# A change to a kernel

A Trainium2 kernel in Tile. Each change is traced through the code before it is run; then its result is given, and at the end why.

## The inputs

From the reference program:

~~~python
D_MODEL = 2048
BATCH = 1
SEQ = 256
DEPTH = 1
HEAD_DIM = 128
NSA_HEADS = 8
NSA_KV_HEADS = 2
NSA_GROUP = NSA_HEADS // NSA_KV_HEADS
CMP_BLOCK = 32
CMP_STRIDE = 16
CMP_HIDDEN = 256
SEL_BLOCK = 64
SEL_TOP = 8
WINDOW = 512
MLA_HEADS = 8
MLA_Q_RANK = 384
MLA_KV_RANK = 256
MLA_NOPE_DIM = 128
MLA_ROPE_DIM = 64
MLA_V_DIM = 128
ROPE_THETA = 10000.0
D_FF = 5632
Q_BLOCK = 128
EPS = 1e-6
NEG = -1e30
FORCE_SCORE = 1e4
NSA_WIDTH = NSA_HEADS * HEAD_DIM
MLA_WIDTH = MLA_HEADS * MLA_V_DIM
MIX_WIDTH = NSA_WIDTH + MLA_WIDTH
NSA_KV_WIDTH = NSA_KV_HEADS * HEAD_DIM
MLA_QK_DIM = MLA_NOPE_DIM + MLA_ROPE_DIM
IN_SPLITS = (NSA_WIDTH,) + (NSA_KV_WIDTH,) * 6 + (NSA_HEADS * 3, MLA_Q_RANK, MLA_KV_RANK, MLA_ROPE_DIM)
IN_DIM = sum(IN_SPLITS)
kernel_name = "hybrid_nsa_mla_macaron_layer"
~~~

The reference program's inputs, by name, type and shape:

~~~text
x: float32 [1, 256, 2048]
ffn1_norm: float32 [1, 2048]
ffn1_w_gate: float32 [1, 2048, 5632]
ffn1_w_up: float32 [1, 2048, 5632]
ffn1_w_down: float32 [1, 5632, 2048]
mix_norm: float32 [1, 2048]
w_in: float32 [1, 2048, 3288]
nsa_q_norm: float32 [1, 128]
nsa_k_norm: float32 [1, 3, 128]
nsa_cmp_pos_k: float32 [1, 32, 128]
nsa_cmp_w1_k: float32 [1, 4096, 256]
nsa_cmp_w2_k: float32 [1, 256, 128]
nsa_cmp_pos_v: float32 [1, 32, 128]
nsa_cmp_w1_v: float32 [1, 4096, 256]
nsa_cmp_w2_v: float32 [1, 256, 128]
mla_q_a_norm: float32 [1, 384]
mla_w_uq: float32 [1, 384, 1536]
mla_kv_a_norm: float32 [1, 256]
mla_w_ukv: float32 [1, 256, 2048]
mla_q_norm: float32 [1, 192]
mla_k_norm: float32 [1, 192]
out_norm_nsa: float32 [1, 1024]
out_norm_mla: float32 [1, 1024]
w_out: float32 [1, 2048, 2048]
ffn2_norm: float32 [1, 2048]
ffn2_w_gate: float32 [1, 2048, 5632]
ffn2_w_up: float32 [1, 2048, 5632]
ffn2_w_down: float32 [1, 5632, 2048]
~~~

## The kernel

This version passes the check below. Parts that the changes do not touch are left out, as marked.

~~~python
from contextlib import ExitStack
import numpy as np
import concourse.bass as bass
from concourse import mybir
F32 = mybir.dt.float32
F32R = mybir.dt.float32r
I32 = mybir.dt.int32
AF = mybir.ActivationFunctionType
ALU = mybir.AluOpType
PSUM = bass.MemoryType.PSUM
P = 128
T = 256
D = 2048
C = D // P
FF = 5632
NF = FF // P
CHS = (4, 6, 6, 6, 6, 6, 6, 4)
FROM = [sum(CHS[:k]) for k in range(len(CHS))]
LAST = len(CHS) - 1
NG = 4
EPS = 1e-6
BIG = -1e30
RAW, SPLIT = 4, 4
BANKS = {"acc": (0, 1, 2, 3), "s": (4, 5), "t": (6, 7), "m": (0, 1, 2, 3, 4, 5, 6), "u": (7,)}
NEVER = 1e9
TOKENS = "0g1c"
WEAVE = "abababab"
MERGE = [(m[0], int(m[1:])) for m in "q0 q1 k0 k1 p0 q2 p1 k2 p2 q3 p3 k3 p4 p5 p6 p7 p8 p9 p10 p11 p12 p13 p14 p15".split()]
PACE = 3.0
FINE = (1, 3, 5)
G_FFN1, G_MIX, G_FFN2 = 0, 16, 32
G_ONSA, G_OMLA, G_CKV, G_CQ = 48, 56, 64, 66
G_NQ, G_NK, G_MQ, G_MK = 69, 70, 73, 74
NPAR = 75
def _layout(inp):
    f = {k: np.asarray(v)[0] for k, v in inp.items()}
    o = {}
    def cols(v, n):
        return v.reshape(n, P).T
    o["x"] = f["x"].T.reshape(C, P, T).transpose(1, 0, 2)
    o["xt"] = f["x"].reshape(2, P, NG, 512).transpose(2, 1, 0, 3)
    o["par"] = np.concatenate(
        [cols(f["ffn1_norm"], 16), cols(f["mix_norm"], 16), cols(f["ffn2_norm"], 16),
# ... lines 44 to 47 left out
    for n in ("ffn1", "ffn2"):
        w = np.stack([f[f"{n}_w_gate"][:, :2 * P], f[f"{n}_w_up"][:, :2 * P]], axis=1)
        o[f"{n}_first"] = w.reshape(4, 4, P, 2, 2, P).transpose(0, 2, 1, 4, 3, 5).reshape(4, P, 4 * 4 * P)
        for m in ("gate", "up"):
            w = f[f"{n}_w_{m}"]
            o[f"{n}_{m}"] = w.reshape(C, P, NF, P).transpose(2, 1, 0, 3).reshape(NF, P, C * P)
        w = f[f"{n}_w_down"]
        b = w[:FROM[LAST] * P].reshape(FROM[LAST] // 2, 2, P, NG // 2, 2, 512)
        b = np.stack([b[:, 0, :, :, 1], b[:, 1, :, :, 0], b[:, 1, :, :, 1], b[:, 0, :, :, 0]], axis=2)
        o[f"{n}_down"] = b.transpose(0, 3, 1, 2, 4).reshape(FROM[LAST] // 2, NG // 2, P, 2048)
        b = w[FROM[LAST] * P:].reshape(CHS[LAST] // 2, 2, P, NG, 512)
        o[f"{n}_rest"] = b.transpose(0, 3, 2, 1, 4).reshape(CHS[LAST] // 2, NG, P, 1024)
    w = f["w_in"]
    def rows4(lo, hi):
        return w[:, lo:hi].reshape(4, 4, P, hi - lo).transpose(0, 2, 1, 3).reshape(4, P, 4 * (hi - lo))
# ... lines 63 to 73 left out
    o["w_ukv"] = f["mla_w_ukv"].reshape(2, P, 4, 512).transpose(2, 1, 0, 3).reshape(4, P, 2 * 512)
    o["w_out"] = f["w_out"].reshape(2, 2, 4, P, NG, 512).transpose(0, 4, 1, 3, 2, 5).reshape(2, NG, 2, P, 4 * 512)
    o["ident"] = np.eye(P, dtype=np.float32)
    o["fold"] = np.concatenate([np.eye(64), np.eye(64)]).astype(np.float32)
# ... lines 78 to 94 left out
    o["rot"] = np.concatenate([cs, cs], axis=2).reshape(2, P, 2, 64).transpose(1, 2, 0, 3)
    return {k: np.ascontiguousarray(v) for k, v in o.items()}
def _emit(tc, a, out):
    with ExitStack() as es:
        es.enter_context(tc.manual_schedule())
        _Layer(tc, a, out, es).run()
class _Engine:
    def __init__(self, layer, eng, cost, scalar=0.0):
        self.layer, self.eng, self.cost, self.scalar, self.clk = layer, eng, cost, scalar, 0.0
    def __getattr__(self, name):
        f = getattr(self.eng, name)
        def call(*args, **kw):
            r = f(*args, **kw)
            aps = [x for x in args if isinstance(x, bass.AP)]
            ins = aps[1:] + [v for k, v in kw.items() if k not in ("out", "accum_out") and isinstance(v, bass.AP)]
            out = kw["out"] if "out" in kw else aps[0]
            n = 1
# ... lines 112 to 127 left out
class _Layer:
    def __init__(self, tc, a, out, es):
        self.tc, self.nc, self.a, self.out = tc, tc.nc, a, out
        self.es = es
        self.cp = es.enter_context(tc.tile_pool(name="cp", bufs=1))
        self.wp = es.enter_context(tc.tile_pool(name="wp", bufs=1))
        self.sp = es.enter_context(tc.tile_pool(name="sp", bufs=1))
        self.ps = es.enter_context(tc.tile_pool(name="ps", bufs=1, space=PSUM))
# ... lines 136 to 141 left out
        self.V = _Engine(self, tc.nc.vector, lambda name, n: 0.07 + n * 0.00104, 0.06)
        self.G = _Engine(self, tc.nc.gpsimd, lambda name, n: 0.155 + n * (0.0004 if name == "memset" else 0.0021))
    def span(self, ap):
        step, lo = ap.ap[0][0], ap.offset
        lo = lo % step if step else lo
        return lo, lo + sum(s * (n - 1) for s, n in ap.ap[1:]) + 1
    def wrote(self, ap, t):
        d = self.times.setdefault(ap.tensor.name, {})
        d[self.span(ap)] = t
    def when(self, ap):
        lo, hi = self.span(ap)
        return max((t for (a, b), t in self.times.get(ap.tensor.name, {}).items() if a < hi and lo < b), default=0.0)
    def mark(self, key, *aps):
        self.ev[key] = max([self.pe.clk] + [self.when(x) for x in aps])
    def at(self, *keys):
        return lambda: max(self.ev.get(k, NEVER) for k in keys)
    def fresh(self, *aps):
        return max(self.when(x) for x in aps)
    def spawn(self, gen, rank=0):
        n = sum(t[2] < rank + (rank > 0) for t in self.side)
        self.side.insert(n, [0.0, gen, rank])
    def weave(self, order, **streams):
        for c in order:
            to = self.n_used + 2
            while self.n_used < to:
                yield next(streams[c])
        for g in streams.values():
            yield from g
    def go(self, dense, until=None):
        dense, hold = list(dense), 0.0
        def due(w):
            return w() if callable(w) else w
        def step(gen):
            w = next(gen, StopIteration)
            return 0.0 if w is None else w
        while dense or (self.side if until is None else until not in self.ev):
            now = self.pe.clk
            while self.half and self.when(self.half[0][1]) <= now:
                self.finish()
            while self.arrived() <= now:
                self.ahead()
            for t in self.side:
                if due(t[0]) <= now and (t[2] < 2 or self.V.clk <= now + PACE):
                    t[0] = step(t[1])
                    if t[0] is StopIteration:
                        self.side.remove(t)
                    break
            else:
                if dense and due(hold) <= now:
                    hold = step(dense[0])
                    if hold is StopIteration:
                        dense.pop(0)
                        hold = 0.0
                else:
                    self.pe.clk = min([max(due(t[0]), self.V.clk - PACE if t[2] > 1 else 0.0) for t in self.side] + ([due(hold)] if dense else [])
                                      + [self.when(x[1]) for x in self.half[:1]] + [self.arrived()])
                    assert self.pe.clk < NEVER, "nothing can go on"
    def bank(self, tag="t"):
        b = BANKS[tag][self.turns.get(tag, 0) % len(BANKS[tag])]
        self.turns[tag] = self.turns.get(tag, 0) + 1
        t = self.ps.tile([P, 512], F32, name=f"ps_{tag}", tag=f"b{b}", bufs=1)
        self.used[b] = t.tensor.name
        return t
    def leave(self, *banks):
        self.free.update(x.tensor.name for x in banks)
    def slot(self, tag="t", n=1):
        def when():
            i = self.turns.get(tag, 0)
            u = [self.used[b] for b in (BANKS[tag][(i + j) % len(BANKS[tag])] for j in range(n)) if b in self.used]
            return max([self.seen.get(x, 0.0) if x in self.free else NEVER for x in u], default=0.0)
        return when
    def mm(self, out, l, r, start, stop):
        n = 1
        for s in r.shape[1:]:
            n *= s
        self.pe_time((1 if r.dtype == F32R and n >= 256 else 4) * n, l, r, out)
        self.nc.tensor.matmul(out, l, r, start=start, stop=stop)
    def pe_time(self, cols, l, r, out):
        pe = self.pe
        pe.clk = max(pe.clk, self.when(l), self.when(r))
        tick = int(pe.clk / 3.413)
        if tick != self.tick[0]:
            self.tick = [tick, 0, tick == self.tick[0] + 1 and self.tick[1] >= 3060]
        self.tick[1] += cols
        pe.clk += cols / (2400 if self.tick[2] else 1200) + 0.0025
        self.wrote(out, pe.clk + 0.25)
    def turn(self, out, src, ident=None):
        self.pe_time(256, src, src, out)
        self.nc.tensor.transpose(out, src, self.ident if ident is None else ident)
    def mm3(self, out, L, R, start, stop):
        self.mm(out, L[0], R[0], start, False)
        self.mm(out, L[0], R[1], False, False)
        self.mm(out, L[1], R[0], False, stop)
    def mm2(self, out, L, R, start, stop):
        self.mm(out, L[0], R, start, False)
        self.mm(out[:, 0], L[1], R[:, 0], False, stop)
    def split(self, hi, lo, src, gain=None):
        if gain is None:
            self.S.copy(hi, src)
            self.V.tensor_sub(lo, src, hi.bitcast(F32))
        else:
            self.S.activation(hi, src, AF.Copy, scale=gain)
            self.V.scalar_tensor_tensor(lo, src, gain, hi.bitcast(F32), op0=ALU.mult, op1=ALU.subtract)
    def rsqrt(self, y, x, tag, scale, add):
        V, G = self.V, self.G
        v, w, t = (self.sp.tile(list(y.shape), F32, name=f"nw_{n}", tag=f"nw_{n}{tag}") for n in "vwt")
        v, w, t = (z[:y.shape[0]] for z in (v, w, t))
        V.tensor_scalar(v, x, scale, add, op0=ALU.mult, op1=ALU.add)
        V.tensor_scalar(w, x, -0.5 * scale, -0.5 * add, op0=ALU.mult, op1=ALU.add)
        V.tensor_scalar(y.bitcast(I32), v.bitcast(I32), 1, None, op0=ALU.logical_shift_right)
# ... lines 252 to 259 left out
        G.tensor_mul(v, v, t)
        G.tensor_scalar(v, v, 1.875, None, op0=ALU.add)
        G.tensor_mul(y, y, v)
    def plan(self):
        seq, way = [], 1
        for k, n in enumerate(CHS):
            gs = [("G", k, i, q) for i in range(0 if k else 2, n) for q in range(4)]
            if not k:
                seq += [("F", 0, 0, 0)] + gs
                continue
            ds = [("D", k - 1, g, j) for g in range(2)[::way] for j in range(CHS[k - 1] // 2)]
            way = -way
            for i, d in enumerate(ds):
                a, b = (len(gs) * x // len(ds) for x in (i, i + 1))
                if n >= len(ds):
                    a, b = (x // 4 * 4 for x in (a, b))
                seq.append(d)
                seq += gs[a:b]
        seq += [("L", LAST, g, q) for g in range(NG) for q in range(CHS[LAST] // 2)]
        return seq
    def weights(self):
        a = self.a
        seq, parts, at = [], [], {}
        def part(key, src, lo, n, kind=None):
            if key not in at:
                at[key] = len(seq)
                seq.append(src)
            parts.append([at[key], lo, n, False, kind])
        def tile(key, src, sizes):
            for i, n in enumerate(sizes):
                part(key, src, sum(sizes[:i]), n)
        def ffn(n):
            for what, k, i, q in self.plan():
                if what == "F":
                    for r in range(4):
                        tile((n, what, r), a[f"{n}_first"][r], [1024, 1024] if parts else [512, 512, 1024])
                elif what == "G":
                    i += FROM[k]
                    part((n, what, i, q // 2), a[f"{n}_{('gate', 'up')[q // 2]}"][i], q % 2 * 1024, 1024)
                elif what == "D":
                    src = a[f"{n}_down"][FROM[k] // 2 + q, i]
                    for kind, (lo, w) in enumerate(((0, 1024), (1024, 1024), (0, 1024), (1024, 512))):
                        part((n, what, k, i, q), src, lo, w, kind)
                else:
                    part((n, what, i, q), a[f"{n}_rest"][q, i], 0, 1024)
        def rows(x, w):
            for i in range(4):
                tile((x.tensor.name, w, i, len(seq)), x[i], [2 * w, 2 * w])
        ffn("ffn1")
        for i in range(0, 4, 2):
            for half in range(2):
                for j in range(2):
                    part(("cmp", i + j), a["w_cmp"][i + j], half * 1024, 1024)
        for x, y in (("w_sel", "w1k"), ("w_win", "w1v")):
            for n, c in enumerate(WEAVE):
                i = WEAVE[:n].count(c)
                tile((x, c, i), a[x if c == "a" else y][i], [1024, 1024])
        for m in TOKENS:
            rows(*{"c": (a["w_ckv"], 320), "g": (a["w_gcq"], 408), "0": (a["w_q"][0], 512), "1": (a["w_q"][1], 512)}[m])
        for m, i in MERGE:
            src, sizes = {"q": (a["w_uq"][i % 4], [768, 384]), "k": (a["w_ukv"][i % 4], [1024]),
                          "p": (a["w_out"][i // 8, i // 2 % 4, i % 2], [1024, 1024])}[m]
            tile(("merge", m, i), src, sizes)
        ffn("ffn2")
        self.seq = seq
        for r in range(len(seq)):
            [p for p in parts if p[0] == r][-1][3] = True
        self.width = [max(p[1] + p[2] for p in parts if p[0] == r) for r in range(len(seq))]
        self.sums = {}
        self.parts = [tuple(p) for p in parts]
        self.raw, self.done, self.before, self.half = {}, {}, {}, []
        self.n_load = self.n_split = self.n_used = 0
    def fetch(self, out, src, free=0.0):
        self.nc.sync.dma_start(out, src)
        n = 1
        for x in out.shape:
            n *= x
        self.dma = max(self.dma, max(free, self.pe.clk) + 1.5) + n * 4 / 360e3
        self.wrote(out, self.dma + 0.1)
    def place(self):
        t = self.raw[self.n_load] = self.wp.tile([P, 2048], F32, name="raw", tag="raw", bufs=RAW)
        self.n_load += 1
        return t
    def load(self, free=0.0):
        if self.n_load < len(self.seq):
            n = self.n_load
            self.fetch(self.place()[:, :self.width[n]], self.seq[n], free)
    def arrived(self):
        if self.n_split >= min(self.n_used + SPLIT, len(self.parts)):
            return NEVER
        if self.parts[self.n_split][0] not in self.raw:
            return NEVER
        return self.when(self.source(self.n_split))
    def coming(self):
        return self.parts[self.n_used][2]
    def source(self, i):
        r, lo, n, _, kind = self.parts[i]
        return (self.sums if kind in (2, 3) else self.raw)[r][:, lo:lo + n]
    def ahead(self):
        r, lo, n, last, kind = self.parts[self.n_split]
        if self.n_split in self.before:
            self.before.pop(self.n_split)()
        if kind == 0:
            b = self.raw[r].rearrange("p (a n) -> p a n", n=512)
            self.sums[r] = self.ap.tile([P, 1536], F32, name="tsum", tag="tsum")
            t = self.sums[r].rearrange("p (a n) -> p a n", n=512)
            self.V.tensor_add(t[:, 0], b[:, 0], b[:, 3])
            self.V.tensor_add(b[:, 3], b[:, 1], b[:, 3])
            self.V.tensor_add(t[:, 1], t[:, 0], b[:, 1])
            self.V.tensor_add(t[:, 2], t[:, 1], b[:, 2])
        hi_t = self.wp.tile([P, 1024], F32R, name="w_hi", tag="w_hi", bufs=SPLIT)
        lo_t = self.wp.tile([P, 1024], F32R, name="w_lo", tag="w_lo", bufs=SPLIT)
        hi, lw, raw = hi_t[:, :n], lo_t[:, :n], self.source(self.n_split)
        self.S.copy(hi, raw)
        self.done[self.n_split] = (hi, lw)
        self.half.append((self.n_split, hi, lw, raw, last))
        self.n_split += 1
    def finish(self):
        _, hi, lw, raw, last = self.half.pop(0)
        self.V.tensor_sub(lw, raw, hi.bitcast(F32))
        if last:
            self.load(self.V.clk)
    def take(self, inner):
        while self.n_split <= self.n_used:
            self.ahead()
        while self.half and self.half[0][0] <= self.n_used:
            self.finish()
        w = self.done.pop(self.n_used)
        return [t.rearrange("p (k n) -> p k n", n=inner) for t in w]
    def norm_chunk(self, h, c, gain):
        self.split(h[:, c, 0], h[:, c, 1], self.xT[c], self.par[:, gain + c:gain + c + 1])
        self.mark(("h", gain, c), h[:, c])
    def columns(self, g):
        return self.x[:, :, g * 512:g * 512 + 512]
    def norm_group(self, h, g, gain, ssq):
        x = self.columns(g)
        yield self.fresh(x)
        for i in range(0, 4, 2):
            yield self.slot()
            pt = self.bank().rearrange("p (c t) -> p c t", c=2)
            for c in range(2):
                for tb in range(2):
# ... lines 402 to 408 left out
        for tb in range(2):
            junk = self.sp.tile([P, 512], F32, name="junk", tag="junk")
            self.S.activation(junk, x[:, tb], AF.Square, accum_out=ssq[:, tb, g:g + 1])
        self.mark(("sq", g), ssq)
    def add_square(self, ssq, x):
        first = self.sum_of is not ssq
        self.sum_of = ssq
        self.n_sum = 1 if first else self.n_sum + 1
        s = ssq if first else self.ap.tile([P, T], F32, name="sqp", tag="sqp")
        self.G.tensor_mul(s, x, x)
        if not first:
            self.G.tensor_add(ssq, ssq, s)
        if self.n_sum == C:
            self.mark("sum", ssq)
    def scratch(self):
        yield lambda: 0.0 if self.n_sq < 2 else NEVER
        self.n_sq += 1
        return self.ap.tile([P, T], F32, name="sq", tag="sq", bufs=2)
    def token_norm(self, ssq, n, key):
        yield self.fresh(ssq)
        yield self.slot()
        p = self.bank()
        for tb in range(2):
            self.mm(p[:, tb:tb + 1], ssq[:, tb * P:tb * P + P], self.ones, True, True)
        rc = self.cp.tile([P, 2], F32, name="rc", tag="rc" + key)
        self.rsqrt(rc, p[:, 0:2], "b", 1.0 / n, EPS)
        self.leave(p)
        return rc
    def spread(self, key, ssq):
        if key == "f1":
            yield self.at("sum")
            self.rc = yield from self.token_norm(ssq, D, key)
        else:
            yield self.at(*(("sq", g) for g in range(NG)))
            for g in range(NG):
                self.ev.pop(("sq", g))
            yield self.fresh(ssq)
            self.rc = self.cp.tile([P, 2], F32, name="rc", tag="rc" + key)
            s = self.sp.tile([P, 2], F32, name="ss", tag="ss")
# ... lines 448 to 450 left out
        yield self.slot()
        p = self.bank()
        for tb in range(2):
            self.turn(p[:, tb * P:tb * P + P], self.rc[:, tb:tb + 1].to_broadcast([P, P]))
        r = self.ap.tile([P, T], F32, name="rb", tag="rb")
        self.S.copy(r, p[:, :T])
        self.leave(p)
        self.rb = r
        self.rq = self.cp.tile([P, 2], F32, name="rq", tag="rq")
        self.V.tensor_scalar(self.rq, self.rc, 0.25, None, op0=ALU.mult)
        self.mark("rb" + key)
    def new_h(self):
        return self.cp.tile([P, C, 2, T], F32R, name="h", tag="h")
    def new_ssq(self):
        return self.cp.tile([P, 2, NG], F32, name="ssg", tag="ssg")
    def ffn(self, ap, h, ssq, after, first):
        key, gain = ("f1", G_FFN1) if first else ("f2", G_FFN2)
        V, S = self.V, self.S
        self.ap = ap
        raw, acts, kept = {}, {}, {}
        def swish(banks, pg, pu, k, i):
            n, (j, m) = FROM[k] + i, divmod(i, 2)
            yield self.at("rb" + key, *([("act", key, n - 1)] if n else []))
            yield self.fresh(pg, pu)
            g, t = (ap.tile([P, T], F32, name=f"ff_{x}", tag=f"ff_{x}", bufs=2) for x in "gt")
            V.tensor_mul(g, pg, self.rb)
            S.activation(t, g, AF.Tanh, scale=0.5)
            yield self.fresh(t)
            V.scalar_tensor_tensor(g, t, 1.0, g, op0=ALU.add, op1=ALU.mult)
            if m == 0:
                if n:
                    yield self.at(("pair", key, n // 2 - 1))
                raw[j] = ap.tile([P, 8, P], F32, name="asum", tag="asum")
            r = raw[j]
            if k == LAST:
                dst = r[:, 2 * m:2 * m + 2]
            else:
                dst = r[:, 0:3:2] if m else r[:, 1:8:6]
            V.tensor_mul(dst, g.rearrange("p (a t) -> p a t", a=2), pu.rearrange("p (a t) -> p a t", a=2))
            self.leave(*banks)
            self.mark(("act", key, n), dst)
            if not m:
                return
            yield self.fresh(r)
            if k == LAST:
                f, r = acts[k][:, j, :, :4], r[:, :4]
            else:
                f = acts[k][:, j]
                V.tensor_sub(r[:, 3:5], r[:, 7:8].to_broadcast([P, 2, P]), r[:, 1:3])
                V.tensor_sub(r[:, 5], r[:, 1], r[:, 4])
                V.tensor_sub(r[:, 6], r[:, 0], r[:, 5])
                r = r[:, :7]
                yield self.fresh(r)
            S.copy(f[:, 0], r)
            yield self.fresh(f[:, 0])
            V.tensor_sub(f[:, 1], r, f[:, 0].bitcast(F32))
            self.mark(("form", key, k, j), f)
            self.mark(("pair", key, n // 2))
        def squares():
            ssq = ap.tile([P, T], F32, name="ssq", tag="ssq")
            for c in range(C):
                yield self.fresh(self.xT[c])
                self.add_square(ssq, self.xT[c])
            yield lambda: self.when(ssq) + 3.0
            yield from self.spread(key, ssq)
        self.spawn(squares() if first else self.spread(key, ssq))
        def room(g):
            if g not in kept:
                kept[g] = ap.tile([P, 7, 512], F32, name=f"sum{g}", tag=f"sum{g}")
            return kept[g]
        def halves(x):
            return x.rearrange("p (a n) -> p a n", a=2)
        def turnover(banks, k, g, first):
            out = room(g)
            for b, x in enumerate(banks):
                yield self.fresh(x)
                if first:
                    S.copy(out[:, b], x)
                else:
                    V.tensor_add(out[:, b], x, out[:, b])
                self.leave(x)
            self.mark(("kept", key, g), out)
            if k == LAST - 1:
                self.spawn(combine(g))
        def combine(g):
            s = room(g)
            x = self.x[:, :, g * 1024:g * 1024 + 1024].rearrange("p t (a n) -> p t a n", a=2)
            yield self.fresh(s)
            if first:
                yield self.at(("x", 2 * g), ("x", 2 * g + 1))
            V.tensor_sub(s[:, 4], s[:, 4], s[:, 0])
            yield
            V.tensor_add(s[:, 5], s[:, 5], s[:, 4])
            yield
            V.tensor_sub(s[:, 6], s[:, 6], s[:, 5])
            yield
            V.tensor_add(s[:, 4:6], s[:, 4:6], s[:, 3:4].to_broadcast([P, 2, 512]))
            yield
            V.tensor_add(s[:, 1], s[:, 0], s[:, 1])
            yield
            V.tensor_add(s[:, 0], s[:, 4], s[:, 2])
            yield
            for tb in range(2):
                V.scalar_tensor_tensor(x[:, tb], s[:, 5 * tb:5 * tb + 2], self.rq[:, tb:tb + 1], x[:, tb], op0=ALU.mult, op1=ALU.add)
                yield
            self.mark(("sum", key, g))
        def added(ps, g):
            x = self.columns(g)
            yield self.fresh(*ps)
            for tb in range(2):
                V.scalar_tensor_tensor(x[:, tb], ps[tb], self.rq[:, tb:tb + 1], x[:, tb], op0=ALU.mult, op1=ALU.add)
            self.leave(*ps)
            yield from after(g)
        def dense():
            plan = self.plan()
            ds = [x[1:3] for x in plan if x[0] == "D" and x[3] == 0]
            nxt = {a: b for a, b in zip(ds, ds[1:])}
            was = {b: a for a, b in zip(ds, ds[1:])}
            began = {next(d for d, e in zip(ds, ds[1:]) if d[1] == g and e[1] != g) for g in range(2)}
            banks, p = None, None
            for what, k, i, q in plan:
                if what == "F" or (what, i, q) == ("G", 0, 0):
                    acts[k] = ap.tile([P, 3, 2, 7, P], F32R, name="act", tag="act", bufs=2)
                if what == "F":
                    yield self.slot("acc", 4)
                    pb = [self.bank("acc")[:, :T] for _ in range(4)]
                    c = 0
                    while c < C:
                        yield self.at(*(("h", gain, x) for x in range(c, c + self.coming() // 512)))
                        w = self.take(P)
                        for j in range(w[0].shape[1] // 4):
                            for b in range(4):
                                self.mm3(pb[b], [x[:, 4 * j + b] for x in w], (h[:, c, 0], h[:, c, 1]), c == 0, c == C - 1)
                            c += 1
                            if j + 1 < w[0].shape[1] // 4:
                                yield
                        self.n_used += 1
                        yield
                    for b in range(2):
                        self.spawn(swish(pb[2 * b:2 * b + 2], pb[2 * b], pb[2 * b + 1], 0, b))
                elif what == "G":
                    if q == 0:
                        yield self.slot("u" if k else "s", 1)
                        p = self.bank("u" if k else "s")
                    m, half = divmod(q, 2)
                    w = self.take(P)
                    for c in range(8):
                        cc = half * 8 + c
                        self.mm3(halves(p)[:, m], [x[:, c] for x in w], (h[:, cc, 0], h[:, cc, 1]), cc == 0, cc == C - 1)
                        if c in FINE:
                            yield
                    self.n_used += 1
                    yield
                    if q == 3:
                        self.spawn(swish([p], halves(p)[:, 0], halves(p)[:, 1], k, i))
                elif what == "D":
                    if first and k == 0 and q == 0:
                        for g in (2 * i, 2 * i + 1):
                            self.fetch(self.columns(g), self.a["xt"][g])
                            self.mark(("x", g), self.columns(g))
                    new = q == 0 and (k == 0 or was[k, i][1] != i)
                    if new:
                        yield self.slot("m", 7)
                        banks = [self.bank("m") for _ in range(7)]
                    yield self.at(("form", key, k, q))
                    f = acts[k][:, q]
                    to = nxt.get((k, i))
                    end = q == CHS[k] // 2 - 1 and (to is None or to[1] != i)
                    for sums in (((1, 0), (6, 2)), ((0, 1), (3, 5)), ((4, 3), (5, 4)), ((2, 6),)):
                        w = self.take(512)
                        for j, (l, o) in enumerate(sums):
                            self.mm3(banks[o], (f[:, 0, l], f[:, 1, l]), [x[:, j] for x in w], new, end)
                        self.n_used += 1
                        yield
                    if end:
                        self.spawn(turnover(banks, k, i, (k, i) in began))
                else:
                    if q == 0:
                        yield self.at(("sum", key, i // 2))
                        yield self.slot("acc", 2)
                        p = [self.bank("acc"), self.bank("acc")]
                    w = self.take(512)
                    yield self.at(("form", key, k, q))
                    f = acts[k][:, q]
                    for j in range(2):
                        for tb in range(2):
                            self.mm3(p[tb], (f[:, 0, 2 * j + tb], f[:, 1, 2 * j + tb]), (w[0][:, j], w[1][:, j]),
                                     q + j == 0, q + 1 == CHS[k] // 2 and j == 1)
                            if tb + j < 2:
                                yield
                    self.n_used += 1
                    yield
                    if q + 1 == CHS[k] // 2:
                        self.spawn(added(p, i))
        self.go([dense()], "rb" + key if first else None)
    def mix(self, h, ssq, after):
        sp, a = self.sp, self.a
        V, S, G = self.V, self.S, self.G
        par = self.par
        mm, turn = self.mm, self.turn
        with self.tc.tile_pool(name="mx", bufs=1) as mx, ExitStack() as early, ExitStack() as lately:
            self.ap = mx
            pool = [mx, early.enter_context(self.tc.tile_pool(name="ea", bufs=1))]
            def const(name, shape, where=0):
                t = pool[where].tile(shape, F32, name=name, tag=name)
                self.fetch(t, a[name])
                return t
            def tile(shape, name, tag=None, bufs=1, dt=F32):
                return pool[0].tile(shape, dt, name=name, tag=tag or name, bufs=bufs)
            def brief(shape, name, tag=None, bufs=1, dt=F32):
                return pool[1].tile(shape, dt, name=name, tag=tag or name, bufs=bufs)
            def dot(out, x, n):
                junk = sp.tile([P, 512], F32, name="junk", tag="junk")[:x.shape[0]]
                V.tensor_tensor_reduce(out=junk[:, :n], in0=x, in1=x, scale=1.0, scalar=0.0,
                                       op0=ALU.mult, op1=ALU.add, accum_out=out)
# ... lines 666 to 686 left out
            def tokens(n, then):
                yield self.slot("acc", 2)
                p = [self.bank("acc"), self.bank("acc")]
                for q in range(8):
                    w = self.take(n)
# ... lines 692 to 700 left out
                    yield
                self.spawn(then(p))
            def cmp_in():
                for i in range(0, 4, 2):
                    p = []
                    for half in range(2):
                        for j in range(2):
                            if half == 0:
                                yield self.slot("acc", 1)
                                p.append(self.bank("acc").rearrange("p (a t) -> p a t", a=2))
                            yield self.at(*(("h", G_MIX, half * 8 + x) for x in range(8)))
                            w = self.take(P)
# ... lines 713 to 718 left out
                            if i + half + j == 0:
                                self.spawn(self.spread("m", ssq))
                            if half:
                                self.spawn(cmp_evict(i + j, p[j]))
                            yield
            def cmp_evict(i, p):
                yield self.at("rbm")
                t = yield from self.scratch()
                S.copy(t, p[:, 1])
                yield self.fresh(t)
                V.tensor_add(t, p[:, 0], t)
                self.leave(p)
                V.tensor_mul(ct[:, i], t, self.rb)
                self.n_sq -= 1
                self.mark(f"ct{i}")
            b = tile([P, 32, 2, 2, 32], "bsp", "mha", dt=F32R)
            blocks = b.rearrange("p j a g n -> p j (a g n)")
            def clear():
                yield self.at("rbm")
                G.memset(b.bitcast(F32), 0.0)
                self.mark("zero", b)
            self.spawn(clear())
            def windows(kv):
                yield self.at(f"ct{2 * kv}", f"ct{2 * kv + 1}", "zero")
                f = brief([P, 2, 32, 15], "blk", bufs=2)
                for g in range(2):
                    row = ct[:, 2 * kv + g]
                    win = bass.AP(tensor=row.tensor, offset=row.offset, ap=[row.ap[0], [1, 32], [16, 15]])
                    V.tensor_add(f[:, g], win, pos[:, kv][:, :, None].to_broadcast([P, 32, 15]))
                if kv:
# ... lines 749 to 755 left out
            def hidden(kv):
                yield self.at(f"blk{kv}")
                yield self.slot("s")
                p = self.bank("s")[:, :256]
                for q in range(8):
                    w = self.take(256)
# ... lines 762 to 770 left out
                if kv == 0:
                    self.mark("hk")
                self.spawn((finish_v if kv else finish_k)(e))
            def gelu(e):
                yield self.fresh(e)
                yield self.slot()
                pt = self.bank()[:, :P].rearrange("p (b n) -> p b n", b=2)
                for b in range(2):
                    mm(pt[:, b], e[:, b * P:b * P + P], fold, True, True)
# ... lines 780 to 792 left out
            def finish_k(e):
                hk = yield from gelu(e)
                yield self.slot()
                pk = self.bank()[:64, :P]
                for b in range(2):
                    mm(pk, hk[:, b], w2[0][:, b], b == 0, b == 1)
# ... lines 799 to 810 left out
                yield self.slot()
                pt = self.bank()[:, :64]
                turn(pt, kc[:64], self.ident[:64, :64])
                V.tensor_scalar(kcT.rearrange("p g n -> p (g n)"), pt, par[:, G_NK:G_NK + 1], None, op0=ALU.mult)
                self.leave(pt)
                self.mark("kcT", kcT)
            def finish_v(e):
# ... lines 818 to 821 left out
                yield self.slot()
                pv = self.bank()[:, :256].rearrange("p (g d) -> p g d", g=2)
                for g in range(2):
                    for b in range(2):
# ... lines 826 to 832 left out
            def keys(m):
                def then(p):
# ... lines 835 to 858 left out
                    for i in range(2):
                        yield self.fresh(ktok[i])
                        yield self.slot()
                        pt = self.bank().rearrange("p (g t) -> p g t", g=2)
                        for tb in range(2):
                            for g in range(2):
# ... lines 865 to 870 left out
            def waiting(shape):
                n = len(wait)
                wait.append(None)
                yield self.at("late", *([f"left{n - 3}"] if n > 2 else []))
                return n, brief([P] + shape, "wait", bufs=3)
            def latent(i, x, n, b0):
# ... lines 877 to 885 left out
                for b in range(k):
                    yield self.fresh(x[:, :, b])
                    yield self.slot()
                    pt = self.bank()
                    for tb in range(2):
                        turn(pt[:, tb * P:tb * P + P], x[:, tb, b])
# ... lines 892 to 896 left out
            def latent_q(p):
# ... lines 898 to 904 left out
                self.leave(*p)
                self.spawn(latent(1, t, n, 2))
                yield self.fresh(gate)
                V.tensor_scalar(gate, gate, 1.0, None, op0=ALU.add)
# ... lines 909 to 911 left out
            def latent_kv(p):
# ... lines 913 to 918 left out
                self.leave(*p)
                self.spawn(latent(0, t, n, 0))
                yield self.fresh(krope)
                for tb in range(2):
# ... lines 923 to 925 left out
            def queries(g):
                def then(p):
# ... lines 928 to 943 left out
                    for i in range(0, 4, 2):
                        yield self.slot()
                        pt = self.bank().rearrange("p (h t) -> p h t", h=2)
                        for j in range(2):
                            for tb in range(2):
# ... lines 949 to 955 left out
            def up_q(i):
                yield self.at("cT1", "late")
                yield self.slot("acc", 2)
                p = yield from self.up(cT, 2, 3, 384)
                self.spawn(up_q_end(i, p))
            def up_k(i):
                yield self.at("cT0")
                yield self.slot("acc", 2)
                p = yield from self.up(cT, 0, 2, 512)
                self.spawn(up_k_end(i, p))
            def arrays():
                if not mla:
                    m = self.cp.tile([P, 32, T], F32, name="mla", tag="h")
                    mla["v"] = m[:, 0:8].rearrange("p (a h) (b d) -> p a (h b) d", a=2, b=2)
                    mla["kT"], mla["qT"], mla["kr"], mla["qr"] = m[:, 8:16], m[:, 16:24], m[:, 24:28], m[:, 28:32]
            def up_turn(src, rope, i, dst, dst_r, g):
                pt = self.bank().rearrange("p (h t) -> p h t", h=2)
                for j in range(2):
                    for tb in range(2):
# ... lines 975 to 978 left out
                yield self.slot()
                pt = self.bank()[:, :T]
                for tb in range(2):
                    turn(pt[:, tb * P:tb * P + P], rope[:, tb].rearrange("p h d -> p (h d)"))
# ... lines 983 to 985 left out
            def up_q_end(i, p):
                arrays()
                ss = brief([P, 2, 2], "mss", bufs=8)
                rs = brief([P, 2, 2], "mrs", bufs=8)
                n, t = yield from waiting([2, 3, P])
                qs = t.rearrange("p a b d -> p a (b d)").rearrange("p a (h d) -> p a h d", h=2)
                for tb in range(2):
                    S.copy(qs[:, tb], p[tb][:, :384].rearrange("p (h d) -> p h d", h=2))
                self.leave(*p)
                self.spawn(up_q_rest(i, n, qs, ss, rs), 2)
            def up_q_rest(i, n, qs, ss, rs):
                yield self.fresh(qs)
# ... lines 998 to 1013 left out
            def up_k_end(i, p):
                ss = brief([P, 2, 2], "mss", bufs=8)
                rs = brief([P, 2, 2], "mrs", bufs=8)
                kv = [x.rearrange("p (h m d) -> p h m d", h=2, m=2) for x in p]
                n, t = yield from waiting([2, 3, P])
                ks = t[:, :, :2]
                for tb in range(2):
                    S.copy(ks[:, tb], kv[tb][:, :, 0])
                    S.copy(mla["v"][:, tb, 2 * i:2 * i + 2], kv[tb][:, :, 1])
                self.leave(*p)
                self.spawn(up_k_rest(i, n, ks, ss, rs), 2)
            def up_k_rest(i, n, ks, ss, rs):
                yield self.at("kr")
# ... lines 1027 to 1046 left out
            def rows(m):
                return tokens(*{"c": (320, latent_kv), "g": (408, latent_q), "0": (512, queries(0)), "1": (512, queries(1))}[m])
            self.spawn(windows(0))
            self.spawn(windows(1))
            self.go([cmp_in(), self.weave(WEAVE, a=tokens(512, keys(0)), b=hidden(0)), self.weave(WEAVE, a=tokens(512, keys(1)), b=hidden(1)),
                     rows(TOKENS[0])], "vcR")
            early.close()
            pool[1] = lately.enter_context(self.tc.tile_pool(name="la", bufs=1))
            self.mark("late")
            oss = [mx.tile([P, T], F32, name=f"oss{i}", tag=f"oss{i}") for i in range(2)]
            HALF = ((0, 128), (128, 256))
# ... lines 1058 to 1086 left out
            def soft(e, z, m, mode, lo, n, tb, s, bias):
                V.tensor_tensor_reduce(out=e[:, lo:lo + n], in0=s, in1=bias[:, lo:lo + n], scale=-1.0, scalar=3e38,
                                       op0=ALU.add, op1=ALU.min, accum_out=m[:, tb, mode:mode + 1])
                S.activation(e[:, lo:lo + n], e[:, lo:lo + n], AF.Exp, scale=-1.0, bias=m[:, tb, mode:mode + 1],
                             accum_out=z[:, tb, mode:mode + 1])
            def flip(e):
                yield self.slot()
                pt = self.bank()[:, :384]
                for i in range(3):
                    turn(pt[:, i * P:i * P + P], e[:, i * P:i * P + P])
                w = brief([P, 384], "p_t", bufs=4)
                S.copy(w, pt)
                self.leave(pt)
                return w
            def weigh(po, w, v, first, last):
                mm(po, v(0), w[:, :T], first, False)
                mm(po[:, P:], v(1), w[:, T:], False, last)
            def gather(po, kb, gain, ss, first):
                mh = mhs[kb // 8][:, kb % 8]
                S.activation(mh[:, 0], po, AF.Copy, scale=par[:, gain:gain + 1])
                s = ss
                if not first:
                    s = mx.tile([P, T], F32, name="sq", tag="sq", bufs=2)
                S.activation(s, po, AF.Square)
                V.scalar_tensor_tensor(mh[:, 1], po, par[:, gain:gain + 1], mh[:, 0].bitcast(F32),
                                       op0=ALU.mult, op1=ALU.subtract)
                self.leave(po)
                if not first:
                    V.tensor_add(ss, ss, s)
            biases = {}
            def bias(hd):
                if hd <= 8:
                    biases[hd] = t = brief([P, 384], "bias", bufs=2)
                    self.fetch(t, a["alibi"][hd] if hd < 8 else a["mask"])
# ... lines 1121 to 1162 left out
            def mla_head(hd):
                i, j = divmod(hd, 2)
                H = hd + 8
# ... lines 1166 to 1199 left out
            def out_norm(half):
                yield self.at(f"o{8 * half + 7}")
                ro[half] = yield from self.token_norm(oss[half], 1024, f"o{half}")
                self.mark(f"ro{half}", ro[half])
# ... lines 1204 to 1225 left out
            def projected(half, g, ps):
                yield self.at(f"ro{half}")
                yield self.fresh(ro[half], *ps)
                x = self.columns(g)
                for tb in range(2):
                    V.scalar_tensor_tensor(x[:, tb], ps[tb], ro[half][:, tb:tb + 1], x[:, tb], op0=ALU.mult, op1=ALU.add)
                self.leave(*ps)
                if half == 1:
                    yield from after(g)
# ... lines 1235 to 1246 left out
            self.go([rows(m) for m in TOKENS[1:]]
                    + [{"q": up_q, "k": up_k, "p": project}[m](i) for m, i in MERGE], "late")
    def up(self, cT, b0, nb, n):
        p = [self.bank("acc"), self.bank("acc")]
        b = 0
# ... lines 1252 to 1264 left out
    def rope(self, out, src, gain, rot, tile, heads):
        V = self.V
        sh = [P, 2, heads, 64]
        g = tile(sh, "ro_g")
        c = tile(sh, "ro_c")
        V.tensor_mul(g, src, gain[:, None, None, :].to_broadcast(sh))
        V.tensor_mul(c, g, rot[:, 0][:, :, None, :].to_broadcast(sh))
        V.tensor_mul(g, g, rot[:, 1][:, :, None, :].to_broadcast(sh))
        V.tensor_sub(out[:, :, :, :32], c[:, :, :, :32], g[:, :, :, 32:])
        V.tensor_add(out[:, :, :, 32:], c[:, :, :, 32:], g[:, :, :, :32])
    def run(self):
        nc, a = self.nc, self.a
        self.weights()
        self.x = self.cp.tile([P, 2, D], F32, name="x")
        self.par = self.cp.tile([P, NPAR], F32, name="par")
        self.ident = self.cp.tile([P, P], F32, name="ident")
        self.ones = self.cp.tile([P, 1], F32, name="ones")
# ... lines 1282 to 1286 left out
        for n, name in enumerate(ph):
            nxt = {}
            def after(g, nxt=nxt, n=n):
                if n + 1 < len(ph):
                    if not nxt:
                        nxt["h"], nxt["ssq"] = self.new_h(), self.new_ssq()
                    yield from self.norm_group(nxt["h"], g, gains[ph[n + 1]], nxt["ssq"])
                else:
                    x = self.columns(g)
                    for tb in range(2):
                        nc.sync.dma_start(self.out[g, :, tb], x[:, tb])
            if name == "mix":
                self.mix(h, ssq, after)
            else:
                with self.tc.tile_pool(name="act", bufs=1) as ap:
# ... lines 1302 to 1306 left out
    def begin(self, ap, h, gain):
        a = self.a
        xT = [ap.tile([P, 14, T], F32, name=f"sum{g}", tag=f"sum{g}") for g in range(2)]
# ... lines 1310 to 1319 left out
            def norm(x=x):
                for i in x:
                    self.norm_chunk(h, i, gain)
# ... lines 1323 to 1325 left out
def kernel(**inputs):
# ... lines 1327 to 1331 left out
    aps = {k: nc.dram_tensor(f"in_{k}", v.shape, mybir.dt.from_np(v.dtype), kind="ExternalInput").ap()
           for k, v in arrays.items()}
    out = nc.dram_tensor("out_0_dram", (NG, P, 2, 512), F32, kind="ExternalOutput").ap()
# ... lines 1335 to 1340 left out
~~~

## The check

Each version is built for the chip and then run in the instruction-level simulator with its race detector on. The run must end, and the outputs must be finite and agree with the reference within bounds. A version can fail by a data race, a semaphore race, a deadlock, NaN or inf, wrong values, a read of memory that it has not written, or a refusal by the build. The simulator fills memory that was never written with NaN and refuses most reads of bytes that still belong to an earlier tile. Tile gives a tile its slot at its first write; tiles of one tag take their slots in the order in which the code first writes them, while other ready work may be reordered; a deadlock over slots is found when the kernel is built. The race detector takes semaphore waits and drains, with what follows from them, as order. Queue order serves between TensorE's matmuls and transposes, except in the row-tile case below; on another engine it does not order a compute instruction's write after an earlier compute instruction's read, whatever the distance. It also counts as data races, when nothing orders them, two engines on one PSUM bank and 32-partition quadrant, reads included; two matmuls from different row tiles of one tiling mode into one bank and quadrant; and two Pool instructions in which different Q7 cores both read or both write the same 16 partitions, the cores being counted from each operand's start partition. A wait on an engine's compute instruction covers its earlier compute instructions. Most reads of SBUF or PSUM bytes last written under another tensor's name are refused, padding included.

## Change 1, to the kernel above

~~~diff
--- before.py
+++ after.py
@@ -359,14 +359,18 @@
         r, lo, n, last, kind = self.parts[self.n_split]
         if self.n_split in self.before:
             self.before.pop(self.n_split)()
-        if kind == 0:
+        if kind is not None:
             b = self.raw[r].rearrange("p (a n) -> p a n", n=512)
-            self.sums[r] = self.ap.tile([P, 1536], F32, name="tsum", tag="tsum")
+            if kind == 0:
+                self.sums[r] = self.ap.tile([P, 1536], F32, name="tsum", tag="tsum")
             t = self.sums[r].rearrange("p (a n) -> p a n", n=512)
-            self.V.tensor_add(t[:, 0], b[:, 0], b[:, 3])
-            self.V.tensor_add(b[:, 3], b[:, 1], b[:, 3])
-            self.V.tensor_add(t[:, 1], t[:, 0], b[:, 1])
-            self.V.tensor_add(t[:, 2], t[:, 1], b[:, 2])
+            if kind == 0:
+                self.V.tensor_add(t[:, 0], b[:, 0], b[:, 3])
+                self.V.tensor_add(b[:, 3], b[:, 1], b[:, 3])
+            elif kind == 1:
+                self.V.tensor_add(t[:, 1], t[:, 0], b[:, 1])
+            elif kind == 2:
+                self.V.tensor_add(t[:, 2], t[:, 1], b[:, 2])
         hi_t = self.wp.tile([P, 1024], F32R, name="w_hi", tag="w_hi", bufs=SPLIT)
         lo_t = self.wp.tile([P, 1024], F32R, name="w_lo", tag="w_lo", bufs=SPLIT)
         hi, lw, raw = hi_t[:, :n], lo_t[:, :n], self.source(self.n_split)
@@ -470,17 +474,19 @@
         raw, acts, kept = {}, {}, {}
         def swish(banks, pg, pu, k, i):
             n, (j, m) = FROM[k] + i, divmod(i, 2)
-            yield self.at("rb" + key, *([("act", key, n - 1)] if n else []))
-            yield self.fresh(pg, pu)
+            yield self.at("rb" + key)
+            yield self.fresh(pg)
             g, t = (ap.tile([P, T], F32, name=f"ff_{x}", tag=f"ff_{x}", bufs=2) for x in "gt")
             V.tensor_mul(g, pg, self.rb)
             S.activation(t, g, AF.Tanh, scale=0.5)
             yield self.fresh(t)
             V.scalar_tensor_tensor(g, t, 1.0, g, op0=ALU.add, op1=ALU.mult)
+            yield self.at(("up", key, n), *([("act", key, n - 1)] if n else []))
             if m == 0:
                 if n:
                     yield self.at(("pair", key, n // 2 - 1))
                 raw[j] = ap.tile([P, 8, P], F32, name="asum", tag="asum")
+            yield self.fresh(pu)
             r = raw[j]
             if k == LAST:
                 dst = r[:, 2 * m:2 * m + 2]
@@ -587,6 +593,7 @@
                         self.n_used += 1
                         yield
                     for b in range(2):
+                        self.mark(("up", key, b))
                         self.spawn(swish(pb[2 * b:2 * b + 2], pb[2 * b], pb[2 * b + 1], 0, b))
                 elif what == "G":
                     if q == 0:
@@ -601,8 +608,10 @@
                             yield
                     self.n_used += 1
                     yield
+                    if q == 1:
+                        self.spawn(swish([p], halves(p)[:, 0], halves(p)[:, 1], k, i))
                     if q == 3:
-                        self.spawn(swish([p], halves(p)[:, 0], halves(p)[:, 1], k, i))
+                        self.mark(("up", key, FROM[k] + i))
                 elif what == "D":
                     if first and k == 0 and q == 0:
                         for g in (2 * i, 2 * i + 1):
~~~

### Trace

1. Hunks in order.
 - `ahead`, condition: `if kind == 0` becomes `if kind is not None`; tag `tsum` is still created only for kind 0.
 - `ahead`, adds: two stay at kind 0, `t[:, 1]` moves to kind 1 and `t[:, 2]` to kind 2. VectorE, SBUF tags `raw` and `tsum`.
 - `swish` head: the wait on `("act", key, n - 1)` and the freshness of `pu` move later; `g` and `t` (tags `ff_g`, `ff_t`, two slots each) are now written earlier.
 - `swish` middle: a new wait on `("up", key, n)` and act n-1, then `yield self.fresh(pu)` after the `asum` tile.
 - `dense`, F: marks `("up", key, b)` for b = 0, 1.
 - `dense`, G: spawns `swish` at q == 1 and marks `up` at q == 3. PSUM bank 7 for k > 0, banks 4 and 5 for k = 0.

2. Are the sums complete before their readers? `part` gives one D tile the kinds 0, 1, 2, 3 in a row, with columns raw 0:1024, raw 1024:2048, sums 0:1024 and sums 1024:1536. Kind 0 writes t0 = b0+b3, then b3 = b1+b3. Kind 1 writes t1 = t0+b1, and its source is b2 and the new b3. Kind 2 writes t2 = t1+b2, and its source is t0 and t1. Kind 3 reads t2. `n_split` rises by one per call, so every producer is emitted before its reader, and the values equal the old ones.

3. Could `raw` be recycled before kind 2 reads b2? The next load comes in `finish` under `if last`, and `last` is set on the tile's final part, kind 3. The late read of b2 precedes that load, so Tile sees the read before the write. All operands are float32 in SBUF with 512 elements per partition, legal on VectorE. For kind 3, `t` is only a view. `source` is called after the adds, and `arrived` for kind 2 consults times that kinds 0 and 1 have already recorded. This hunk closes.

4. Does `swish` read a bank while TensorE writes it? For k > 0, p is bank 7; the gate is columns 0:256 and the up product columns 256:512. After q = 1 the gate has had 16 chunks with `cc == 15` as its stop. `V.tensor_mul(g, pg, self.rb)` is then emitted among the matmuls of q = 2 and 3. The Trainium skill's PSUM page makes two engines on one bank and quadrant a collision, even on other columns. The semaphores here are derived from the accesses, and the tracker serializes any same-bank pair of two engines within one tensor. The VectorE read waits for the matmuls emitted before it, and the following matmul waits for that read. That costs time but leaves no unordered pair. No manual critical section surrounds these lines.

5. Does the up group's first matmul harm the gate? `cc == 0` on half 1 sets the start flag and clears written-bits over the whole bank. The same skill page says that only bits are cleared, not data. The gate group is complete at that point, so no later matmul accumulates into columns 0:256. The gate value is intact.

6. Can `pu` be read early? The marks `("up", key, n)` come after the last matmul of q = 3, and for F after the c loop. `at` returns NEVER until a key exists, so the `tensor_mul` with `pu` is emitted after all up matmuls. The index `FROM[k] + i` equals `n` in `swish`; for F, k = 0, so n = b. Both key sets match. `leave` comes after that read.

7. Do two slots of `ff_g` suffice? Previously act n-1 came before the first write of `g`, so one swish at a time held one. Now several may. For k > 0, bank 7 is the only `u` bank and `slot("u")` needs `leave`, which follows the last read of `g`; one swish per bank means one holder, plus swish 3 from bank 5 at the boundary. For n = 4, swish 4 and swish 3 make two. Two slots suffice there.

8. At k = 0: swishes 0 and 1 sit on `acc` banks, 2 on bank 4, 3 on bank 5, and all wait for `rb`. `spawn` with rank 0 counts entries with rank below 0, giving index 0, so the newest goes to the front. With only 0 and 1 pending when `rb` arrives: swish 1 writes `g` in slot one and waits for act 0; swish 0 takes slot two, finishes and marks act 0. No cycle.

9. With swish 2 pending as well: 2 takes slot one, 1 takes slot two, and 0 needs a third `g`. Its write would wait for the `g` of swish 2 or of swish 1, whose later VectorE instructions wait for act 1 or act 0, and thus for act 0. That is a slot cycle. The question is whether swish 2 is spawned before `rbf1`.

10. Estimate from the code's clock. G costs 0.155 + 256 × 0.0021 = 0.69 µs, and 31 operations give about 21.5 µs; starting near 3 µs, the squares end near 25, plus 3.0, plus norm and turn, about 31 to 33 µs. F has 192 matmuls of 256 columns, about 21 µs warm, from near 5 µs with a cold stretch, ending near 28. Half of a G block is 48 matmuls, about 5.2 µs, so swish 2 appears near 33 to 34. Parts of `begin`, `rsqrt` and `spread` are left out, so the order is close and not decided by printed lines.

11. For the second feed-forward, `rbf2` follows the last `sq`, while F still has its last four chunks, about 5 µs, and the gate half another 5 µs. The reciprocal root is a few small operations, so swish 2 comes later there.

12. Weighing. Sums, bank sharing, up marks and values all close. The riskiest new access is the read of `pg` beside writes to the same bank, closed by same-bank serialization. What remains is the slot cycle of step 9, which needs three swishes waiting on `rb` in the first feed-forward; the estimate puts `rb` slightly earlier. The forecast is a pass, with a build-time deadlock as the main alternative.

Verdict before the run: it passes the check (chance of passing: 64 in 100).

### Result

The version deadlocked.

~~~text
DeadlockException: Deadlock detected!
Tile ff_g_543 (needed by I-545, InstTensorTensor from kernel.py::107) is waiting for a slot of tag 'ff_g' (without tag= or offset=, a tile's tag is its name) of pool 'act' (bufs=2); all of that tag's slots are held by ff_g_514, ff_g_518.
Tile raw_564 (needed by I-565, InstDMACopy from kernel.py::333) is waiting for a slot of tag 'raw' (without tag= or offset=, a tile's tag is its name) of pool 'wp' (bufs=4); all of that tag's slots are held by raw_304, raw_351, raw_397, raw_477.
If the tiles on a line above must be live at the same time, raise bufs= for their tag or give some of them another tag.
  line 1344, in kernel: with tile.TileContext(nc) as tc:
~~~

## Trying a fix

Step 9 found it: three swishes past `rbf1`, two slots. `ff_g_514` and `ff_g_518` hold them; I-545 needs `ff_g_543`, ahead on VectorE of the holders' last reads; `raw_564` is stuck behind. Waiting for act n-2 bounds `ff_g` and `ff_t` without space.

~~~diff
--- before.py
+++ after.py
@@ -475,5 +475,5 @@
         def swish(banks, pg, pu, k, i):
             n, (j, m) = FROM[k] + i, divmod(i, 2)
-            yield self.at("rb" + key)
+            yield self.at("rb" + key, *([("act", key, n - 2)] if n > 1 else []))
             yield self.fresh(pg)
             g, t = (ap.tile([P, T], F32, name=f"ff_{x}", tag=f"ff_{x}", bufs=2) for x in "gt")
~~~

The act marks follow in order, and each comes after the last read of that swish's `g`, so when swish n writes, only n-1 can still hold a slot; `ff_t` is bounded likewise. No tile grows and no wait points at a later swish. What could still show is another one-slot tag, such as `tsum`, reused before its pending subtraction is emitted, now that the emission order has moved. That seems unlikely. Chance of passing: 85 in 100.

The patched version deadlocked.

~~~text
DeadlockException: Deadlock detected!
Tile tsum_7304 (needed by I-7305, InstTensorTensor from kernel.py::107) is waiting for a slot of tag 'tsum' (without tag= or offset=, a tile's tag is its name) of pool 'act' (bufs=1); all of that tag's slots are held by tsum_7157.
Tile raw_7319 (needed by I-7320, InstDMACopy from kernel.py::333) is waiting for a slot of tag 'raw' (without tag= or offset=, a tile's tag is its name) of pool 'wp' (bufs=4); all of that tag's slots are held by raw_7127, raw_7139, raw_7170, raw_7312.
If the tiles on a line above must be live at the same time, raise bufs= for their tag or give some of them another tag.
  line 1344, in kernel: with tile.TileContext(nc) as tc:
~~~

### A second try, on top of the first

The first fault is gone: no `ff_g` is named; one it hid shows. `tsum_7304`, first written by I-7305, wants the only slot, which `tsum_7157` holds. Kind 2 now emits the `t[:, 2]` add, so kind 3 becomes due only when that add is done. By then `n_used` may have risen, and the `arrived` loop calls `ahead` for kind 3 and the next tile's kind 0 with no `finish` between. That kind 0 add stands on VectorE ahead of the subtraction still in `half`, the old sums' last read. `raw_7312` and `raw_7319` follow it and wait too. The move of that add out of kind 0 set this off. Kind 0 must first finish pending kinds 2 and 3; in `ahead` this also covers `take`, without a second buffer.

~~~diff
--- before.py
+++ after.py
@@ -363,4 +363,6 @@
             b = self.raw[r].rearrange("p (a n) -> p a n", n=512)
             if kind == 0:
+                while any(self.parts[x[0]][4] in (2, 3) for x in self.half):
+                    self.finish()
                 self.sums[r] = self.ap.tile([P, 1536], F32, name="tsum", tag="tsum")
             t = self.sums[r].rearrange("p (a n) -> p a n", n=512)
~~~

Every reader of the old sums, copies, adds and subtractions, is now emitted before the new first write, so one `tsum` slot suffices. `finish` still goes in queue order and follows each emitted copy, so its load sees all readers of its `raw` slot. The new risk is a changed emission order exposing another single-buffer tag behind this one; the printed waits on `asum` and the banks still hold their order, so that weighs little. Chance of passing: 85 in 100.

The patched version passed the check.

The run confirms that both patched tags keep their slots; the patched version was not run on a chip. It cures both faults, and the head of swish n gives up running before act n-2. Three corrections. "only n-1 can still hold a slot": n+1 may write before n, though never more than two hold. "`raw_7312` and `raw_7319` follow it and wait too": `raw_7312` is listed as a holder. "the next tile's kind 0": it is the next D tile's, and the loop also passes the gate or up parts in between; with `SPLIT` at 4 it reaches that kind 0 with kind 3 still pending only where those parts are two.

## Why change 1 failed

A slot frees only when its tile's last reader has run, and VectorE runs in the order in which the code emits. A first write on VectorE emitted ahead of the VectorE read that frees its slot therefore waits for something behind itself. Before the change, the wait on `("act", key, n - 1)` kept one swish at a time on `ff_g`.

The same rule decides the second fault. Before the change, the adds at kind 0 recorded the times of the sources of kinds 2 and 3 together, so kind 3 was not held up until a later add was done. Where `plan` puts only two gate or up parts between two D tiles, as it does twice at k = 7, nothing enforced that kind 3's subtraction preceded the next kind 0; the passing kernel relied on timing there, and the `while any(...)` loop now enforces it.

On a chip. The build stops while the instructions are being ordered, so no program exists and nothing reaches a chip.

The trace in hindsight. Step 9 found the first cycle, three swishes on a two-slot tag, but asked only "whether swish 2 is spawned before `rbf1`". That condition is too narrow: swish 2 need only come before the last multiply of swish 0 is emitted, after `yield self.fresh(t)` and further yields. The ids, two heads back to back and the third 25 later, make swishes 1 and 0 the likely holders, not 2 and 1. The "No cycle" of step 8 has the same gap: it holds only if swish 2 does not write its `g` before that multiply.

Step 10 put `rb` at 31 to 33 µs and swish 2 at 33 to 34. That margin could not carry a pass when the heads, activations and multiplies of swishes 1 and 0 still had to fit in it. Steps 11 and 12 relied on the narrow condition too.

Steps 2 and 3 checked the order of the sums and the recycling of `raw`, and closed the hunk. Neither asked when the single `tsum` slot is free again, though the moved add delays kind 3, whose subtraction in `finish` is the last read. That was the second fault. For the same reason step 12 was wrong that the sums close and that only the cycle of step 9 remains.

Step 7 expected swish 3 still to hold a slot beside swish 4. The first D step precedes the G blocks of k = 1, and `yield self.slot("m", 7)` needs banks 4 and 5 left first. That slip is harmless.

To carry over. When a change lets a task write a rotating tile before the wait that kept tasks in turn, or delays a tile's last read, count the tiles of its tag that can be first written before any of them has had its last read emitted, and compare that with `bufs`. Under `tc.manual_schedule()`, as here, a first write beyond `bufs` deadlocks when the read that must free a slot is behind it on the same engine, or waits for work that is. A close timing estimate does not replace a wait that enforces the limit.
